# A change to a kernel

A Trainium2 kernel in Tile for eight cores. Each change is traced through the code before it is run; then its result is given, and at the end why.

## The inputs

From the reference program:

~~~python
D_MODEL = 1024
BATCH = 1
SEQ = 256
DEPTH = 1
DEC_BATCH = 1
DEC_SEQ = 1024
PAST_LEN = 128
N_META = 16
ATTN_WIDTH = D_MODEL // 2
POOL_WIDTH = D_MODEL // 2
MIX_WIDTH = ATTN_WIDTH + POOL_WIDTH
N_ATTN_HEADS = 4
ATTN_DV = ATTN_WIDTH // N_ATTN_HEADS
ATTN_DQK = ATTN_DV // 2
QK_COLS = N_ATTN_HEADS * 2 * ATTN_DQK
POOL_WINDOWS = (2, 4, 8, 16)
N_POOL_GROUPS = len(POOL_WINDOWS)
POOL_GROUP = POOL_WIDTH // N_POOL_GROUPS
IN_COLS = 2 * QK_COLS + ATTN_WIDTH + POOL_WIDTH
D_FF = 2816
N_BUCKETS = 32
MAX_DISTANCE = 128
Q_BLOCK = 128
EPS = 1e-6
kernel_name = "hymba_diffattn_pool_macaron_encoder"
_drawn_inputs = setup_float32
def setup_float32(seed: int = 0) -> dict:
    key = jax.random.key(0)
    ks = jax.random.split(key, 32)
    f32 = jnp.float32
    def nrm(k, shape, scale):
        return jax.random.normal(k, shape, f32) * scale
    def gain(k, shape):
        return 1.0 + 0.02 * jax.random.normal(k, shape, f32)
    return {
        "x_prompt": nrm(ks[0], (BATCH, SEQ, D_MODEL), 1.0),
        "x_sample": nrm(ks[1], (DEC_BATCH, DEC_SEQ, D_MODEL), 1.0),
        "meta_tokens": nrm(ks[2], (N_META, D_MODEL), 1.0),
        "rel_bias_table": nrm(ks[3], (N_BUCKETS, N_ATTN_HEADS), 0.5),
        "norm_ffn1": gain(ks[4], (DEPTH, D_MODEL)),
        "ffn1_w_gate": nrm(ks[5], (DEPTH, D_MODEL, D_FF), D_MODEL ** -0.5),
        "ffn1_w_up": nrm(ks[6], (DEPTH, D_MODEL, D_FF), D_MODEL ** -0.5),
        "ffn1_w_down": nrm(ks[7], (DEPTH, D_FF, D_MODEL), D_FF ** -0.5),
        "norm_mix": gain(ks[8], (DEPTH, D_MODEL)),
        "w_in": nrm(ks[9], (DEPTH, D_MODEL, IN_COLS), D_MODEL ** -0.5),
        "lambda_q1": nrm(ks[10], (DEPTH, ATTN_DQK), 0.1),
        "lambda_k1": nrm(ks[11], (DEPTH, ATTN_DQK), 0.1),
        "lambda_q2": nrm(ks[12], (DEPTH, ATTN_DQK), 0.1),
        "lambda_k2": nrm(ks[13], (DEPTH, ATTN_DQK), 0.1),
        "subln_gain": gain(ks[14], (DEPTH, ATTN_DV)),
        "pool_w": nrm(ks[15], (DEPTH, N_POOL_GROUPS, POOL_GROUP, POOL_GROUP), POOL_GROUP ** -0.5),
        "pool_scale": 1.0 + 0.1 * jax.random.normal(ks[16], (DEPTH, POOL_WIDTH), f32),
        "w_out": nrm(ks[17], (DEPTH, MIX_WIDTH, D_MODEL), MIX_WIDTH ** -0.5),
        "norm_ffn2": gain(ks[18], (DEPTH, D_MODEL)),
        "ffn2_w_gate": nrm(ks[19], (DEPTH, D_MODEL, D_FF), D_MODEL ** -0.5),
        "ffn2_w_up": nrm(ks[20], (DEPTH, D_MODEL, D_FF), D_MODEL ** -0.5),
        "ffn2_w_down": nrm(ks[21], (DEPTH, D_FF, D_MODEL), D_FF ** -0.5),
        "norm_final": gain(ks[22], (D_MODEL,)),
    }
def setup_float32(seed=0):
    import zlib
    import numpy as np
    out = dict(_drawn_inputs(seed))
    spreads = {}
    factors = {'norm_ffn1': 5.617,
     'norm_mix': 2.991,
     'lambda_q1': 200.0,
     'subln_gain': 119.135,
     'norm_ffn2': 25.93,
     'norm_final': 22.502,
     'lambda_q2': 64.0,
     'lambda_k2': 33.496,
     'pool_scale': 7.147}
    for name, (base, spread) in spreads.items():
        noise = np.random.default_rng([zlib.crc32(name.encode()), seed]).standard_normal(out[name].shape)
        drawn = base * np.exp(spread * noise) if base else spread * noise
        out[name] = __import__('jax').numpy.asarray(drawn.astype(out[name].dtype))
    for name, factor in factors.items():
        out[name] = (out[name] * factor).astype(out[name].dtype)
    return out
def setup_inputs():
    return {k: jnp.asarray(v).astype(jnp.bfloat16) for k, v in setup_float32(0).items()}
~~~

## The kernel

This version passes the check below. Lines that stand in the diff are not repeated here, as marked.

~~~python
import math
import numpy as np
import concourse.bass as bass
import concourse.tile as tile
from concourse import mybir
BF = mybir.dt.bfloat16
FH = mybir.dt.float16
F32 = mybir.dt.float32
AF = mybir.ActivationFunctionType
ALU = mybir.AluOpType
PSUM = bass.MemoryType.PSUM
# ... lines 12 to 17 stand in the diff
MSCALE = 2.0 ** -6
def input_shard_spec():
    return {
        "x_sample": (None, CORES8, None),
        "x_prompt": (None, CORES8, None),
        "meta_tokens": (CORES8, None),
    }
def _bucket(rel):
    ret = np.where(rel > 0, 16, 0)
    n = np.abs(rel)
    nf = np.maximum(n, 1).astype(np.float32)
    large = 8 + (np.log(nf / np.float32(8)) / np.float32(math.log(16.0)) * np.float32(8)).astype(np.int32)
    large = np.minimum(large, 15)
    return ret + np.where(n < 8, n, large)
def _onehot():
    rel = np.arange(NLINE) - 1039
    b = _bucket(rel)
    return (b[None, :] == np.arange(32)[:, None]).astype(np.float32)
def _counts():
    out = np.zeros((8, 4, NQ), np.float32)
    for r in range(8):
        for g, w in enumerate((2, 4, 8, 16)):
            for base, n, length, lo in ((16 + 128 * r, 128, 1040, 0), (16 + 32 * r, 32, 272, 128)):
                pos = base + np.arange(n)
                c = np.clip(pos + w // 2, 0, length) - np.clip(pos - w // 2, 0, length)
                out[r, g, lo:lo + n] = 1.0 / c
    return out.reshape(8, 4 * NQ)
def kernel(tc, ins, outs):
    nc = tc.nc
    act, dve, pe, pool, sp = nc.scalar, nc.vector, nc.tensor, nc.gpsimd, nc.sync
    def bcast_mid(ap, n):
        return ap
    with tc.tile_pool(name="const", bufs=1) as cp, tc.tile_pool(name="gu", bufs=10) as gup, tc.tile_pool(
        name="dn", bufs=4
    ) as dnp, tc.tile_pool(name="work", bufs=1) as wk, tc.tile_pool(
# ... lines 53 to 71 stand in the diff
            u = gup.tile([128, 8, 256], BF, name="wu", tag="w")
            for t, nm in ((g, pref + "_w_gate"), (u, pref + "_w_up")):
                sp.dma_start(out=t[:], in_=ins[nm][0].rearrange("(k p) f -> p k f", p=128)[:, :, c * 256:(c + 1) * 256])
            return g, u
        def load_dn(pref, c):
            t = dnp.tile([128, 22, 256], BF, name="wd")
            sp.dma_start(out=t[:], in_=ins[pref + "_w_down"][0].rearrange("(f p) d -> p f d", p=128)[:, :, c * 256:(c + 1) * 256])
            return t
        idf = cp.tile([128, 128], FH, name="idf")
        idb = cp.tile([128, 128], BF, name="idb")
        for t in (idf, idb):
            pool.memset(t[:], 1.0)
            pool.affine_select(out=t[:], in_=t[:], pattern=[[-1, 128]], compare_op=ALU.is_equal, fill=0.0, base=0, channel_multiplier=1)
        idr = cp.tile([128, 128], BF, name="idr")
        pool.memset(idr[:], 1.0)
# ... lines 87 to 95 stand in the diff
        for i, nm in enumerate(("lambda_q1", "lambda_k1", "lambda_q2", "lambda_k2")):
            pool.dma_start(out=lamv[:, i, :], in_=ins[nm][:, :].to_broadcast([128, 64]))
        oneh = nc.inline_tensor(_onehot().astype(np.float32), name="bucket_onehot")
        cnts = nc.inline_tensor(_counts(), name="pool_counts")
        tab = cp.tile([32, 4], BF, name="tab")
        pool.dma_start(out=tab[:], in_=ins["rel_bias_table"][:, :])
        rc = cp.tile([128, 4, NQ], F32, name="rc")
        pool.dma_start(out=rc[:].rearrange("p g t -> p (g t)"), in_=cnts[bass.ds(pid, 1), :].to_broadcast([128, 4 * NQ]))
        pw = cp.tile([128, 4, 128], BF, name="pw")
        pool.dma_start(out=pw[:], in_=ins["pool_w"][0].rearrange("g c d -> c g d"))
        xT = wk.tile([128, 8, NR], BF, name="xT")
        xn = wk.tile([128, 8, NR], FH, name="xn")
        with tc.tile_pool(name="ps0", bufs=2, space=PSUM) as pp:
            pv = pp.tile([128, 38], BF, name="pv")
            pe.transpose(pv[:, 0:37], vecs[0:37, :], idb[0:37, 0:37])
            dve.tensor_copy(gv[:, 0:37], pv[:, 0:37])
            sq2 = wk.tile([128, 2, 1024], BF, name="sq2", tag="kall")
            xh2 = wk.tile([128, 2, 1024], FH, name="xh2", tag="vall")
# ... lines 114 to 120 stand in the diff
                act.activation(rs[:n], lg[:n], AF.Exp, scale=-0.5)
                xh = xh2[:, i, :]
                dve.tensor_scalar(out=xh[:n], in0=t[:n], scalar1=rs[:n], scalar2=None, op0=ALU.mult)
                pt = pp.tile([128, 8, 128], FH, name="pt")
                for k in range(8):
                    pe.transpose(pt[:, k, 0:n], xh[:n, k * 128:(k + 1) * 128], idf[:n, :n])
                for k in range(8):
                    dve.tensor_scalar(out=xn[:, k, c0:c0 + n], in0=pt[:, k, 0:n], scalar1=gv[:, G1 + k:G1 + k + 1], scalar2=None, op0=ALU.mult)
            for t, n, c0 in ((xs, 128, 0), (xp, 34, 128)):
                pt = pp.tile([128, 8, 128], BF, name="ptb")
                for k in range(8):
                    pe.transpose(pt[:, k, 0:n], t[:n, k * 128:(k + 1) * 128], idb[:n, :n])
                act.activation(xT[:, :, c0:c0 + n], pt[:, :, 0:n], AF.Copy)
        oh = wk.tile([32, NLINE], BF, name="oh", tag="kall")
        pool.dma_start(out=oh[:], in_=oneh[:, :])
        Wb = cp.tile([128, 4, 1040], BF, name="Wb")
        Wp = cp.tile([128, 272], BF, name="Wp")
        line = nc.dram_tensor("bias_line", [4, NLINE], BF)
        lineS = nc.dram_tensor("bias_line_s", [4, 1168], BF)
        lineP = nc.dram_tensor("bias_line_p", [4, 304], BF)
        lsb = wk.tile([4, NLINE], BF, name="lsb", tag="vall")
        for i in range(0, NLINE, 512):
            n = min(512, NLINE - i)
            pl = psl.tile([128, 512], F32, name="pl")
            pe.matmul(pl[0:4, 0:n], lhsT=tab[:], rhs=oh[:, i:i + n], start=True, stop=True)
            dve.tensor_copy(lsb[:, i:i + n], pl[0:4, 0:n])
        pool.dma_start(out=line[:, :], in_=lsb[:])
        pool.dma_start(out=lineS[:, :], in_=line[:, bass.ds(pid * (-128) + 896, 1168)])
        pool.dma_start(out=lineP[:, :], in_=line[:, bass.ds(pid * (-32) + 992, 304)])
        Wr = wk.tile([128, 4, 1040], BF, name="Wr", tag="vall")
        Wpr = wk.tile([128, 272], BF, name="Wpr")
        pool.dma_start(out=Wr[:], in_=bass.AP(lineS, 0, [[1, 128], [1168, 4], [1, 1040]]))
        for b in range(4):
            pool.dma_start(out=Wpr[32 * b:32 * b + 32, :], in_=bass.AP(lineP, (3 - b) * 304, [[1, 32], [1, 272]]))
        for h in range(5):
            for lo, n, to in ((0, 16, 1024), (16, 512, 0), (528, 512, 512)) if h < 4 else ((0, 16, 256), (16, 256, 0)):
                pl = psl.tile([128, 512], F32, name="pl")
                rhs, dst = (Wr[:, h, lo:lo + n], Wb[:, h, to:to + n]) if h < 4 else (Wpr[:, lo:lo + n], Wp[:, to:to + n])
                pe.matmul(pl[:, 0:n], lhsT=idr[:], rhs=rhs, start=True, stop=True)
                dve.tensor_copy(dst, pl[:, 0:n])
        coef = cp.tile([128, 2], F32, name="coef")
        epso = cp.tile([128, 1], F32, name="epso")
        lp = cp.tile([128, 2, 64], F32, name="lp")
        lsum = cp.tile([128, 2], F32, name="lsum")
        lam = cp.tile([128, 3], F32, name="lam")
        dve.tensor_tensor(out=lp[:], in0=lamv[:, 0::2, :], in1=lamv[:, 1::2, :], op=ALU.mult)
        dve.tensor_reduce(out=lsum[:], in_=lp[:], axis=mybir.AxisListType.X, op=ALU.add)
        le = cp.tile([128, 2], F32, name="le")
        act.activation(le[:], lsum[:], AF.Exp)
        dve.scalar_tensor_tensor(out=lam[:, 0:1], in0=le[:, 0:1], scalar=0.2, in1=le[:, 1:2], op0=ALU.add, op1=ALU.subtract)
        act.activation(lam[:, 2:3], lam[:, 0:1], AF.Abs)
        dve.tensor_scalar(out=lam[:, 1:2], in0=lam[:, 2:3], scalar1=1.0, scalar2=None, op0=ALU.add)
# ... lines 173 to 225 stand in the diff
        pT = wk.tile([128, 4, NR], FH, name="pT")
        hsrc = wk.tile([128, 4, 34], FH, name="hsrc")
        q0 = wk.tile([128, 4, NQ], FH, name="q0")
        q1 = wk.tile([128, 4, NQ], FH, name="q1")
        dve.memset(q0[64:128], 0.0)
        dve.memset(q1[0:64], 0.0)
        kall = wk.tile([128, 8, 4, NR], FH, name="kall")
        vall = wk.tile([128, 8, 512], FH, name="vall")
        vpa = [wk.tile([128, 512], FH, name=f"vpa{j}") for j in range(2)]
        vma = wk.tile([16, 512], FH, name="vma")
        hall = wk.tile([128, 10, 4, 34], FH, name="hall")
        dve.memset(hall[:, 9], 0.0)
        with tc.tile_pool(name="psp", bufs=4, space=PSUM) as pp, tc.tile_pool(name="psv", bufs=2, space=PSUM) as pv:
            ph = [pp.tile([128, NR], F32, name="pk") for _ in range(4)]
            for k in range(8):
                for h in range(4):
                    pe.matmul(ph[h][:], lhsT=wk_[h // 2][:, k, h % 2 * 128:h % 2 * 128 + 128], rhs=un[:, k, :], start=k == 0, stop=k == 7)
            for h in range(4):
                if h % 2:
                    act.activation(kT[:, h, :], ph[h][:], AF.Copy)
                else:
                    dve.tensor_copy(kT[:, h, :], ph[h][:])
            for t, n, c0 in ((vs, 128, 0), (vp, 34, 128)):
                pvv = pv.tile([128, 512], F32, name="pv")
                for j in range(2):
                    for k in range(8):
                        pe.matmul(pvv[0:n, j * 256:(j + 1) * 256], lhsT=un[:, k, c0:c0 + n], rhs=wv_[j][:, k, :], start=k == 0, stop=k == 7)
                act.activation(t[0:n, :], pvv[0:n, :], AF.Copy)
            for g in range(4):
                pk = pp.tile([128, NR], F32, name="pk")
                for k in range(8):
                    pe.matmul(pk[:], lhsT=wp_[g // 2][:, k, g % 2 * 128:g % 2 * 128 + 128], rhs=un[:, k, :], start=k == 0, stop=k == 7)
                dve.tensor_copy(pT[:, g, :], pk[:])
            for a, b in ((0, 0), (8, 120), (16, 128), (24, 152)):
                dve.tensor_copy(hsrc[:, :, a:a + 8], pT[:, :, b:b + 8])
            dve.tensor_copy(hsrc[:, :, 32:34], pT[:, :, 160:162])
            for h in range(4):
                pk = pp.tile([128, NR], F32, name="pk")
                for k in range(8):
                    pe.matmul(pk[:, 0:NQ], lhsT=wq_[h // 2][:, k, h % 2 * 128:h % 2 * 128 + 128], rhs=un[:, k, 0:NQ], start=k == 0, stop=k == 7)
                act.activation(q0[0:64, h, :], pk[0:64, 0:NQ], AF.Copy, scale=0.125)
                dve.tensor_scalar(out=q1[64:128, h, :], in0=pk[64:128, 0:NQ], scalar1=0.125, scalar2=None, op0=ALU.mult)
            lst = [
                (kall[:], kT[:], "R p h t -> S p R h t"),
                (vall[:], vs[:], "R p f -> S p R f"),
                (vpa[0][:], vp[0:16, :], "R p f -> S (R p) f"),
                (vpa[1][:], vp[16:32, :], "R p f -> S (R p) f"),
                (vma[:], vp[32:34, :], "R p f -> S (R p) f"),
                (hall[:, 1:9], hsrc[:], "R p g t -> S p R g t"),
            ]
            with tc.collective(replica_groups=GROUPS, shared_outs=[d for d, _, _ in lst], sems=len(lst)) as cc:
                for i, (d, s, pat) in enumerate(lst):
                    cc.remote_dma_broadcast_einops(d, s, remote_sem=cc.sems[i], repeat=pat)
                for i, (d, s, pat) in enumerate(lst):
                    cc.wait_inc(cc.sems[i], 16, acquire=[d])
        st = wk.tile([128, 4, 192], F32, name="st")
        pool.tensor_copy(hall[:, 0, :, 8:16].rearrange("p g (r m) -> p g r m", r=4), hall[:, 5:9, :, 32:34].rearrange("p r g m -> p g r m"))
        pool.tensor_copy(hall[:, 0, :, 24:32], hall[:, 0, :, 8:16])
        pool.tensor_copy(st[:, :, 8:136], pT[:, :, 0:128])
        pool.tensor_copy(st[:, :, 152:184], pT[:, :, 128:160])
        for a, d, b in ((0, 0, 8), (136, 2, 0), (144, 0, 24), (184, 2, 16)):
            pool.tensor_copy(st[:, :, a:a + 8], hall[:, bass.ds(pid + d, 1), :, b:b + 8].squeeze(1))
        pooled = wk.tile([128, 4, NQ], FH, name="pooled")
        cur, width = st, 192
        for g, w in enumerate((2, 4, 8, 16)):
            half = w // 2
            nw = width - half
            nx = wk.tile([128, 4, 192], F32, name=f"pl{g}", tag=f"pl{g % 2}")
            pool.tensor_tensor(out=nx[:, g:4, 0:nw], in0=cur[:, g:4, 0:nw], in1=cur[:, g:4, half:half + nw], op=ALU.add)
            cur, width = nx, nw
            tmp = wk.tile([128, NQ], F32, name="ptmp")
            pool.tensor_tensor(out=tmp[:, 0:128], in0=nx[:, g, 8 - half:136 - half], in1=rc[:, g, 0:128], op=ALU.mult)
            pool.tensor_tensor(out=tmp[:, 128:160], in0=nx[:, g, 152 - half:184 - half], in1=rc[:, g, 128:160], op=ALU.mult)
# ... lines 299 to 316 stand in the diff
                dve.tensor_tensor(out=al[:], in0=al[:], in1=coef[:], op=ALU.mult)
# ... lines 318 to 324 stand in the diff
                for b0 in range(0, len(blocks), 4):
                    bl = blocks[b0:b0 + 4]
                    pa = pA.tile([128, 4, 128], F32, name="pa")
                    for i, (lo, n) in enumerate(bl):
                        for c in range(2):
                            pe.matmul(pa[0:n, i, :], lhsT=Ps[c][:, lo:lo + n], rhs=dg[c][:], start=c == 0, stop=c == 1)
                    full = sum(1 for _, n in bl if n == 128)
                    for i0, i1, n in ((0, full, 128), (full, len(bl), 16)):
                        if i1 > i0:
                            if (b0 // 4) % 2:
# ... lines 335 to 340 stand in the diff
                for c, q in enumerate((q0, q1)):
                    S = pS.tile([128, 2, 512], F32, name="S")
                    for b in range(2):
# ... lines 344 to 443 stand in the diff
~~~

## The check

Each version is built for the chip and then run in the instruction-level simulator with its race detector on. The run must end, and the outputs must be finite and agree with the reference within bounds. A version can fail by a data race, a semaphore race, a deadlock, NaN or inf, wrong values, a read of memory that it has not written, or a refusal by the build. The simulator fills memory that was never written with NaN and refuses most reads of bytes that still belong to an earlier tile. Tile gives a tile its slot at its first write; tiles of one tag take their slots in the order in which the code first writes them, while other ready work may be reordered; a deadlock over slots is found when the kernel is built.

## Change 1, to the kernel above

~~~diff
--- before.py
+++ after.py
@@ -12,6 +12,8 @@
 CORES8 = ("core_a", "core_b", "hbm")
 GROUPS = [list(range(8))]
 EPS = 1e-6
+LNEXP = "natural_log_exp_and_others"
+SILU = "silu_and_others"
 NR = 162
 NQ = 160
 NLINE = 2304
@@ -53,19 +55,20 @@
         name="rot", bufs=2
     ) as rot:
         pid = pool.partition_id()
-        psl_cm = tc.tile_pool(name="psl", bufs=2, space=PSUM)
+        psl_cm = tc.tile_pool(name="psl", bufs=1, space=PSUM)
         psl = psl_cm.__enter__()
         xs = wk.tile([128, 1024], BF, name="xs")
         xp = wk.tile([34, 1024], BF, name="xp")
         sp.dma_start(out=xs[:], in_=ins["x_sample"][0])
-        sp.dma_start(out=xp[0:32, :], in_=ins["x_prompt"][0])
-        sp.dma_start(out=xp[32:34, :], in_=ins["meta_tokens"][:, :])
+        act.dma_start(out=xp[0:32, :], in_=ins["x_prompt"][0])
+        act.dma_start(out=xp[32:34, :], in_=ins["meta_tokens"][:, :])
+        act.preload_act_table_set(LNEXP)
         vecs = cp.tile([38, 128], BF, name="vecs")
         vrows = [("norm_ffn1", 8), ("norm_mix", 8), ("norm_ffn2", 8), ("norm_final", 8), ("subln_gain", 1), ("pool_scale", 4)]
         o = 0
         for name, n in vrows:
             src = ins[name][:] if len(ins[name].shape) == 1 else ins[name][0]
-            act.dma_start(out=vecs[o:o + n, :], in_=src.rearrange("(k p) -> k p", p=128))
+            pool.dma_start(out=vecs[o:o + n, :], in_=src.rearrange("(k p) -> k p", p=128))
             o += n
         def load_gu(pref, c):
             g = gup.tile([128, 8, 256], BF, name="wg", tag="w")
@@ -87,9 +90,11 @@
         pool.affine_select(out=idr[:], in_=idr[:], pattern=[[1, 128]], compare_op=ALU.is_equal, fill=0.0, base=-127, channel_multiplier=1)
         ones = cp.tile([128, 128], BF, name="ones")
         dve.memset(ones[:], 1.0)
+        warm = psl.tile([128, 512], F32, name="pl")
+        for _ in range(40):
+            pe.matmul(warm[:, 0:128], lhsT=ones[:], rhs=ones[:], start=True, stop=True)
         epsc = cp.tile([128, 1], F32, name="epsc")
         dve.memset(epsc[:], EPS)
-        act.preload_act_table_set("natural_log_exp_and_others")
         gv = cp.tile([128, 38], F32, name="gv")
         G1, G2, G3, G4, GS, GP = 0, 8, 16, 24, 32, 33
         lamv = cp.tile([128, 4, 64], BF, name="lamv")
@@ -114,7 +119,10 @@
             for i, (t, n, c0) in enumerate(((xs, 128, 0), (xp, 34, 128))):
                 sq = sq2[:, i, :]
                 ss = rot.tile([128, 1], F32, name="ssx")
-                act.activation(sq[:n], t[:n], AF.Square, accum_out=ss[:n])
+                if i == 0:
+                    act.activation(sq[:n], t[:n], AF.Square, accum_out=ss[:n])
+                else:
+                    dve.tensor_tensor_reduce(out=sq[:n], in0=t[:n], in1=t[:n], scale=1.0, scalar=0.0, op0=ALU.mult, op1=ALU.add, accum_out=ss[:n])
                 lg = rot.tile([128, 1], F32, name="lgx")
                 act.activation(lg[:n], ss[:n], AF.Ln, bias=epsc[:n], scale=1.0 / 1024)
                 rs = rot.tile([128, 1], F32, name="rsx")
@@ -173,53 +181,63 @@
         dve.reciprocal(out=coef[:, 0:1], in_=lam[:, 1:2])
         dve.scalar_tensor_tensor(out=coef[:, 1:2], in0=lam[:, 0:1], scalar=-1.0, in1=coef[:, 0:1], op0=ALU.mult, op1=ALU.mult)
         dve.scalar_tensor_tensor(out=epso[:], in0=coef[:, 0:1], scalar=EPS, in1=coef[:, 0:1], op0=ALU.mult, op1=ALU.mult)
-        def ffn(pref, src, resid, gcol, n, dst, nxt, dns):
-            m = wk.tile([128, 22, n], FH, name="m")
-            with tc.tile_pool(name="psg" + pref, bufs=3, space=PSUM) as pp, tc.tile_pool(
-                name="psd" + pref, bufs=2, space=PSUM
-            ) as pd, tc.tile_pool(name="pss" + pref, bufs=1, space=PSUM) as pq:
-                for c in range(11):
-                    wg, wu = load_gu(pref, c)
-                    for j in range(2):
-                        f = 2 * c + j
-                        ps = pp.tile([128, 2, n], F32, name="psgu")
-                        for i, w in enumerate((wg, wu)):
-                            for k in range(8):
-                                pe.matmul(ps[:, i, :], lhsT=w[:, k, j * 128:(j + 1) * 128], rhs=src[:, k, 0:n], start=k == 0, stop=k == 7)
-                        sg = rot.tile([128, n], F32, name="sg")
-                        act.activation(sg[:], ps[:, 0, :], AF.Silu)
-                        dve.scalar_tensor_tensor(out=m[:, f, :], in0=ps[:, 1, :], scalar=MSCALE, in1=sg[:], op0=ALU.mult, op1=ALU.mult)
-                pss = pq.tile([128, n], F32, name="pss")
-                for c in range(4):
-                    wd = dns[c] if dns else load_dn(pref, c)
-                    for j in range(2):
-                        d = 2 * c + j
-                        ps = pd.tile([128, n], F32, name="psd")
-                        for f in range(22):
-                            pe.matmul(ps[:], lhsT=wd[:, f, j * 128:(j + 1) * 128], rhs=m[:, f, :], start=f == 0, stop=f == 21)
-                        dve.scalar_tensor_tensor(out=dst[:, d, 0:n], in0=ps[:], scalar=0.5 / MSCALE, in1=resid[:, d, 0:n], op0=ALU.mult, op1=ALU.add)
-                        sq = rot.tile([128, n], BF, name="sqh")
-                        act.activation(sq[:], dst[:, d, 0:n], AF.Square)
-                        pe.matmul(pss[:], lhsT=ones[:], rhs=sq[:], start=d == 0, stop=d == 7)
-                finish_norm(pss, dst, gcol, n, nxt)
+        def ffn_up(pref, src, n, m, pp):
+            last = None
+            for c in range(11):
+                w = load_gu(pref, c)
+                ps = [[pp.tile([128, n], F32, name="psgu") for _ in range(2)] for _ in range(2)]
+                order = [(k, j, i) for k in range(8) for j in range(2) for i in range(2)] if c == 0 else [
+                    (k, j, i) for j in range(2) for i in range(2) for k in range(8)]
+                for k, j, i in order:
+                    pe.matmul(ps[j][i][:], lhsT=w[i][:, k, j * 128:(j + 1) * 128], rhs=src[:, k, 0:n], start=k == 0, stop=k == 7)
+                for j in range(2):
+                    sg = rot.tile([128, n], F32, name="sg")
+                    last = act.activation(sg[:], ps[j][0][:], AF.Silu)
+                    dve.scalar_tensor_tensor(out=m[:, 2 * c + j, :], in0=ps[j][1][:], scalar=MSCALE, in1=sg[:], op0=ALU.mult, op1=ALU.mult)
+            with tc.issue_after(last.ins):
+                act.preload_act_table_set(LNEXP)
+        def ffn_down(wd, d, m, resid, dst, n, pd):
+            j = d % 2
+            ps = pd.tile([128, n], F32, name="psd")
+            for f in range(22):
+                pe.matmul(ps[:], lhsT=wd[:, f, j * 128:(j + 1) * 128], rhs=m[:, f, :], start=f == 0, stop=f == 21)
+            dve.scalar_tensor_tensor(out=dst[:, d, 0:n], in0=ps[:], scalar=0.5 / MSCALE, in1=resid[:, d, 0:n], op0=ALU.mult, op1=ALU.add)
+            sq = rot.tile([128, n], BF, name="sqh")
+            act.activation(sq[:], dst[:, d, 0:n], AF.Square)
+            return sq
         def finish_norm(pss, dst, gcol, n, nxt):
             lg = rot.tile([128, n], F32, name="lgh")
-            act.activation(lg[:], pss[:], AF.Ln, bias=epsc[:], scale=1.0 / 1024)
+            act.activation(lg[:], pss if isinstance(pss, bass.AP) else pss[:], AF.Ln, bias=epsc[:], scale=1.0 / 1024)
             rs = rot.tile([128, n], F32, name="rsh")
-            act.activation(rs[:], lg[:], AF.Exp, scale=-0.5)
+            last = act.activation(rs[:], lg[:], AF.Exp, scale=-0.5)
             for d in range(8):
                 dve.scalar_tensor_tensor(out=nxt[:, d, 0:n], in0=dst[:, d, 0:n], scalar=gv[:, gcol + d:gcol + d + 1], in1=rs[:], op0=ALU.mult, op1=ALU.mult)
+            return last
+        gs8 = cp.tile([128, 1], F32, name="gs8")
+        dve.tensor_scalar(out=gs8[:], in0=gv[:, GS:GS + 1], scalar1=0.8, scalar2=None, op0=ALU.mult)
         h1 = wk.tile([128, 8, NR], F32, name="h1")
         un = wk.tile([128, 8, NR], FH, name="un")
-        ffn("ffn1", xn, xT, G2, NR, h1, un, None)
+        m = wk.tile([128, 22, NR], FH, name="m")
+        with tc.tile_pool(name="psg1", bufs=4, space=PSUM) as pp, tc.tile_pool(name="psd1", bufs=2, space=PSUM) as pd, tc.tile_pool(
+            name="pss1", bufs=1, space=PSUM
+        ) as pq:
+            ffn_up("ffn1", xn, NR, m, pp)
+            pss = pq.tile([128, NR], F32, name="pss")
+            for d in range(8):
+                if d % 2 == 0:
+                    wd = load_dn("ffn1", d // 2)
+                sq = ffn_down(wd, d, m, xT, h1, NR, pd)
+                pe.matmul(pss[:], lhsT=ones[:], rhs=sq[:], start=d == 0, stop=d == 7)
+            finish_norm(pss, h1, G2, NR, un)
         psl_cm.__exit__(None, None, None)
+        after_exchange = []
         def load_cols(nm, c):
             t = gup.tile([128, 8, 256], BF, name="wc", tag="w")
-            sp.dma_start(out=t[:], in_=ins[nm][0].rearrange("(k p) f -> p k f", p=128)[:, :, c * 256:(c + 1) * 256])
+            ld = sp.dma_start(out=t[:], in_=ins[nm][0].rearrange("(k p) f -> p k f", p=128)[:, :, c * 256:(c + 1) * 256])
+            if nm == "w_out":
+                after_exchange.append(ld)
             return t
         wk_, wv_, wp_, wq_ = [[load_cols("w_in", 2 * c + j) for j in range(2)] for c in (1, 2, 3, 0)]
-        wo = [load_cols("w_out", c) for c in range(4)]
-        dn2 = [load_dn("ffn2", c) for c in range(4)]
         kT = wk.tile([128, 4, NR], FH, name="kT")
         vs = wk.tile([128, 512], FH, name="vs")
         vp = wk.tile([34, 512], FH, name="vp")
@@ -299,18 +317,12 @@
             pool.tensor_tensor(out=pooled[:, g, :], in0=tmp[:], in1=pT[:, g, 0:NQ], op=ALU.subtract)
         mix = wk.tile([128, 8, NQ], FH, name="mix", tag="un")
         oT = wk.tile([128, 4, NQ], F32, name="oT")
+        h2 = wk.tile([128, 8, NQ], F32, name="h2")
+        xn2 = wk.tile([128, 8, NQ], FH, name="xn2", tag="xn")
+        wo, dn2 = [], []
         with tc.tile_pool(name="psS", bufs=2, space=PSUM) as pS, tc.tile_pool(name="psM", bufs=1, space=PSUM) as pM, tc.tile_pool(
             name="psA", bufs=2, space=PSUM
         ) as pA, tc.tile_pool(name="psO", bufs=1, space=PSUM) as pO, tc.tile_pool(name="att", bufs=2) as at:
-            sm = pM.tile([128, 8, 16], F32, name="sm")
-            for h in range(4):
-                for c, q in enumerate((q0, q1)):
-                    pe.matmul(sm[:, 2 * h + c, :], lhsT=q[:, h, 0:128], rhs=kall[:, :, h, 160:162], start=True, stop=True)
-            po = pO.tile([128, 4, 128], F32, name="po")
-            def softmax(L, n, mx, P, pout, s):
-                nm = at.tile([128, 1], F32, name="nm")
-                dve.tensor_scalar(out=nm[:], in0=mx, scalar1=-1.0, scalar2=None, op0=ALU.mult)
-                act.activation(pout, L, AF.Exp, bias=nm[:], accum_out=s)
             def diags(s):
                 al = at.tile([128, 2], F32, name="al")
                 dve.reciprocal(out=al[:], in_=s[:])
@@ -318,7 +330,7 @@
                 dg = []
                 for c in range(2):
                     t = at.tile([128, 128], FH, name=f"dg{c}")
-                    dve.tensor_scalar(out=t[:], in0=idf[:], scalar1=al[:, c:c + 1], scalar2=None, op0=ALU.mult)
+                    pool.tensor_scalar(out=t[:], in0=idf[:], scalar1=al[:, c:c + 1], scalar2=None, op0=ALU.mult)
                     dg.append(t)
                 return dg
             def turn(Ps, dg, blocks, aT):
@@ -335,6 +347,43 @@
                                 dve.tensor_copy(aT[0:n, b0 + i0:b0 + i1, :], pa[0:n, i0:i1, :])
                             else:
                                 act.activation(aT[0:n, b0 + i0:b0 + i1, :], pa[0:n, i0:i1, :], AF.Copy)
+            S = pS.tile([128, 2, 512], F32, name="S")
+            Ps = []
+            s = at.tile([128, 2], F32, name="s")
+            for c, q in enumerate((q0, q1)):
+                for h in range(4):
+                    pe.matmul(S[32 * h:32 * h + 32, c, 0:256].rearrange("p (r j) -> p r j", r=8), lhsT=q[:, h, 128:160], rhs=kall[:, :, h, 128:160], start=True, stop=True, tile_position=(0, 32 * h))
+                    pe.matmul(S[32 * h:32 * h + 32, c, 256:272], lhsT=q[:, h, 128:160], rhs=kall[:, :, h, 160:162], start=True, stop=True, tile_position=(0, 32 * h))
+            sm = pM.tile([128, 8, 16], F32, name="sm")
+            for h in range(4):
+                for c, q in enumerate((q0, q1)):
+                    pe.matmul(sm[:, 2 * h + c, :], lhsT=q[:, h, 0:128], rhs=kall[:, :, h, 160:162], start=True, stop=True)
+            for c in range(2):
+                L = at.tile([128, 1040], F32, name="L")
+                mm = at.tile([128, 2], F32, name="mm")
+                first = dve.tensor_tensor_reduce(out=L[:, 0:272], in0=S[:, c, 0:272], in1=Wp[:], scale=-1.0, scalar=3.0e38, op0=ALU.add, op1=ALU.min, accum_out=mm[:, 0:1])
+                P = at.tile([128, 272], FH, name=f"Pp{c}")
+                sc = at.tile([128, 2], F32, name="sc")
+                act.activation(P[:, 0:256].rearrange("p (j r q) -> p r j q", j=2, r=8), L[:, 0:256].rearrange("p (r j q) -> p r j q", j=2, r=8), AF.Exp, bias=mm[:, 0:1], scale=-1.0, accum_out=sc[:, 0:1])
+                act.activation(P[:, 256:272], L[:, 256:272], AF.Exp, bias=mm[:, 0:1], scale=-1.0, accum_out=sc[:, 1:2])
+                dve.tensor_tensor(out=s[:, c:c + 1], in0=sc[:, 0:1], in1=sc[:, 1:2], op=ALU.add)
+                Ps.append(P)
+                if c == 0:
+                    wo = [load_cols("w_out", i) for i in range(4)]
+                    dn2 = [load_dn("ffn2", i) for i in range(4)]
+                    for ld in after_exchange:
+                        tc.add_manual_dep(ld.ins, first.ins.name, mybir.DependencyInfo(mybir.DependencyClass.Sync, mybir.DependencyReason.DATA), reason="prefetch behind the exchange")
+            dg = diags(s)
+            aTp = at.tile([128, 3, 128], FH, name="aTp")
+            turn(Ps, dg, [(0, 128), (128, 128), (256, 16)], aTp)
+            def prompt_pv():
+                pop = pA.tile([128, 4, 128], F32, name="pa")
+                for h in range(4):
+                    for j in range(2):
+                        pe.matmul(pop[:, h, 0:32], lhsT=vpa[j][:, h * 128:(h + 1) * 128], rhs=aTp[:, j, 32 * h:32 * h + 32], start=j == 0, stop=False)
+                    pe.matmul(pop[:, h, 0:32], lhsT=vma[:, h * 128:(h + 1) * 128], rhs=aTp[0:16, 2, 32 * h:32 * h + 32], start=False, stop=True)
+                act.activation(oT[:, :, 128:160], pop[:, :, 0:32], AF.Copy)
+            po = pO.tile([128, 4, 128], F32, name="po")
             for h in range(4):
                 Ps = []
                 s = at.tile([128, 2], F32, name="s")
@@ -344,100 +393,123 @@
                         pe.matmul(S[:, b, :].rearrange("p (r j) -> p r j", r=4), lhsT=q[:, h, 0:128], rhs=kall[:, 4 * b:4 * b + 4, h, 0:128], start=True, stop=True)
                     L = at.tile([128, 1040], F32, name="L")
                     mm = at.tile([128, 2], F32, name="mm")
-                    dve.tensor_tensor_reduce(out=L[:, 1024:1040], in0=sm[:, 2 * h + c, :], in1=Wb[:, h, 1024:1040], scale=1.0, scalar=-3.0e38, op0=ALU.add, op1=ALU.max, accum_out=mm[:, 0:1])
-                    dve.tensor_tensor_reduce(out=L[:, 0:1024], in0=S[:].rearrange("p b j -> p (b j)"), in1=Wb[:, h, 0:1024], scale=1.0, scalar=mm[:, 0:1], op0=ALU.add, op1=ALU.max, accum_out=mm[:, 1:2])
+                    dve.tensor_tensor_reduce(out=L[:, 1024:1040], in0=sm[:, 2 * h + c, :], in1=Wb[:, h, 1024:1040], scale=-1.0, scalar=3.0e38, op0=ALU.add, op1=ALU.min, accum_out=mm[:, 0:1])
+                    dve.tensor_tensor_reduce(out=L[:, 0:1024], in0=S[:].rearrange("p b j -> p (b j)"), in1=Wb[:, h, 0:1024], scale=-1.0, scalar=mm[:, 0:1], op0=ALU.add, op1=ALU.min, accum_out=mm[:, 1:2])
                     P = at.tile([128, 1040], FH, name=f"P{c}")
-                    softmax(L[:], 1040, mm[:, 1:2], P, P[:], s[:, c:c + 1])
+                    act.activation(P[:], L[:], AF.Exp, bias=mm[:, 1:2], scale=-1.0, accum_out=s[:, c:c + 1])
                     Ps.append(P)
                 dg = diags(s)
                 aT = at.tile([128, 9, 128], FH, name="aT")
                 turn(Ps, dg, [(128 * i, 128) for i in range(8)] + [(1024, 16)], aT)
+                if h == 0:
+                    prompt_pv()
                 for b in range(8):
                     pe.matmul(po[:, h, :], lhsT=vall[:, b, h * 128:(h + 1) * 128], rhs=aT[:, b, :], start=b == 0, stop=False)
                 pe.matmul(po[:, h, :], lhsT=vma[:, h * 128:(h + 1) * 128], rhs=aT[0:16, 8, :], start=False, stop=True)
                 act.activation(oT[:, h, 0:128], po[:, h, :], AF.Copy)
-            S = pS.tile([128, 2, 512], F32, name="S")
-            Ps = []
-            s = at.tile([128, 2], F32, name="s")
-            for c, q in enumerate((q0, q1)):
-                for h in range(4):
-                    pe.matmul(S[32 * h:32 * h + 32, c, 0:256].rearrange("p (r j) -> p r j", r=8), lhsT=q[:, h, 128:160], rhs=kall[:, :, h, 128:160], start=True, stop=True, tile_position=(0, 32 * h))
-                    pe.matmul(S[32 * h:32 * h + 32, c, 256:272], lhsT=q[:, h, 128:160], rhs=kall[:, :, h, 160:162], start=True, stop=True, tile_position=(0, 32 * h))
-                L = at.tile([128, 1040], F32, name="L")
-                mm = at.tile([128, 2], F32, name="mm")
-                dve.tensor_tensor_reduce(out=L[:, 0:272], in0=S[:, c, 0:272], in1=Wp[:], scale=1.0, scalar=-3.0e38, op0=ALU.add, op1=ALU.max, accum_out=mm[:, 0:1])
-                P = at.tile([128, 1040], FH, name=f"P{c}")
-                softmax(L[:, 0:272], 272, mm[:, 0:1], P, P[:, 0:272], s[:, c:c + 1])
-                P2 = at.tile([128, 272], FH, name=f"Pp{c}")
-                pool.tensor_copy(P2[:, 0:256].rearrange("p (j r q) -> p j r q", j=2, r=8), P[:, 0:256].rearrange("p (r j q) -> p j r q", j=2, r=8))
-                pool.tensor_copy(P2[:, 256:272], P[:, 256:272])
-                Ps.append(P2)
-            dg = diags(s)
-            aT = at.tile([128, 9, 128], FH, name="aT")
-            turn(Ps, dg, [(0, 128), (128, 128), (256, 16)], aT)
-            pop = pM.tile([128, 4, 32], F32, name="pop", tag="sm")
-            for h in range(4):
-                for j in range(2):
-                    pe.matmul(pop[:, h, :], lhsT=vpa[j][:, h * 128:(h + 1) * 128], rhs=aT[:, j, 32 * h:32 * h + 32], start=j == 0, stop=False)
-                pe.matmul(pop[:, h, :], lhsT=vma[:, h * 128:(h + 1) * 128], rhs=aT[0:16, 2, 32 * h:32 * h + 32], start=False, stop=True)
-            act.activation(oT[:, :, 128:160], pop[:], AF.Copy)
-        with tc.tile_pool(name="psn", bufs=1, space=PSUM) as pn, tc.tile_pool(name="psw", bufs=3, space=PSUM) as pw_:
-            for h in range(4):
                 sq = rot.tile([128, NQ], BF, name="sqo")
                 act.activation(sq[:], oT[:, h, :], AF.Square)
-                pso = pw_.tile([128, NQ], F32, name="pwo")
-                pe.matmul(pso[:], lhsT=ones[:], rhs=sq[:], start=True, stop=True)
+                pso = pA.tile([128, 4, 128], F32, name="pa")
+                pso = pso[:].rearrange("p a b -> p (a b)")[:, 0:NQ]
+                pe.matmul(pso, lhsT=ones[:], rhs=sq[:], start=True, stop=True)
                 lg = rot.tile([128, NQ], F32, name="lgo")
-                act.activation(lg[:], pso[:], AF.Ln, bias=epso[:], scale=1.0 / 128)
+                act.activation(lg[:], pso, AF.Ln, bias=epso[:], scale=1.0 / 128)
                 rs = rot.tile([128, NQ], F32, name="rso")
                 act.activation(rs[:], lg[:], AF.Exp, scale=-0.5)
-                tm = rot.tile([128, NQ], F32, name="tmo")
-                dve.scalar_tensor_tensor(out=tm[:], in0=oT[:, h, :], scalar=gv[:, GS:GS + 1], in1=rs[:], op0=ALU.mult, op1=ALU.mult)
-                dve.tensor_scalar(out=mix[:, h, :], in0=tm[:], scalar1=0.8, scalar2=None, op0=ALU.mult)
-            for g in range(4):
-                pg = pw_.tile([128, NQ], F32, name="pwo")
-                pe.matmul(pg[:], lhsT=pw[:, g, :], rhs=pooled[:, g, :], start=True, stop=True)
-                dve.tensor_scalar(out=mix[:, 4 + g, :], in0=pg[:], scalar1=gv[:, GP + g:GP + g + 1], scalar2=None, op0=ALU.mult)
-            h2 = wk.tile([128, 8, NQ], F32, name="h2")
-            xn2 = wk.tile([128, 8, NQ], FH, name="xn2", tag="xn")
-            pss = pn.tile([128, NQ], F32, name="pss2")
-            for d in range(8):
-                ps = pw_.tile([128, NQ], F32, name="pwo")
-                for i, k in enumerate((4, 5, 6, 7, 0, 1, 2, 3)):
-                    pe.matmul(ps[:], lhsT=wo[d // 2][:, k, d % 2 * 128:d % 2 * 128 + 128], rhs=mix[:, k, :], start=i == 0, stop=i == 7)
-                dve.tensor_tensor(out=h2[:, d, :], in0=ps[:], in1=h1[:, d, 0:NQ], op=ALU.add)
-                sq = rot.tile([128, NQ], BF, name="sqh")
-                act.activation(sq[:], h2[:, d, :], AF.Square)
-                pe.matmul(pss[:], lhsT=ones[:], rhs=sq[:], start=d == 0, stop=d == 7)
-            finish_norm(pss, h2, G3, NQ, xn2)
+                dve.scalar_tensor_tensor(out=mix[:, h, :], in0=oT[:, h, :], scalar=gs8[:], in1=rs[:], op0=ALU.mult, op1=ALU.mult)
+                if h == 2:
+                    for g in range(4):
+                        pg = pA.tile([128, 4, 128], F32, name="pa")
+                        pg = pg[:].rearrange("p a b -> p (a b)")[:, 0:NQ]
+                        pe.matmul(pg, lhsT=pw[:, g, :], rhs=pooled[:, g, :], start=True, stop=True)
+                        dve.tensor_scalar(out=mix[:, 4 + g, :], in0=pg, scalar1=gv[:, GP + g:GP + g + 1], scalar2=None, op0=ALU.mult)
+            pss = pO.tile([128, 4, 128], F32, name="pss2", tag="po")
+            pss = pss[:].rearrange("p a b -> p (a b)")[:, 0:NQ]
+            for d0 in (0, 4):
+                tiles = [pS.tile([128, 2, 512], F32, name="S") for _ in range(2)]
+                pw_ = [tiles[i // 2][:, i % 2, 0:NQ] for i in range(4)]
+                for ks in ((4, 5, 6, 7, 0, 1, 2), (3,)):
+                    for i in range(4):
+                        d = d0 + i
+                        for k in ks:
+                            pe.matmul(pw_[i], lhsT=wo[d // 2][:, k, d % 2 * 128:d % 2 * 128 + 128], rhs=mix[:, k, :], start=k == 4, stop=k == 3)
+                for i in range(4):
+                    d = d0 + i
+                    dve.tensor_tensor(out=h2[:, d, :], in0=pw_[i], in1=h1[:, d, 0:NQ], op=ALU.add)
+                    sq = rot.tile([128, NQ], BF, name="sqh")
+                    act.activation(sq[:], h2[:, d, :], AF.Square)
+                    pe.matmul(pss, lhsT=ones[:], rhs=sq[:], start=d == 0, stop=d == 7)
+            rsl = finish_norm(pss, h2, G3, NQ, xn2)
+            with tc.issue_after(rsl.ins):
+                act.preload_act_table_set(SILU)
         h3 = wk.tile([128, 8, NQ], F32, name="h3", tag="h1")
-        yT = wk.tile([128, 8, NQ], BF, name="yT", tag="xT")
-        ffn("ffn2", xn2, h2, G4, NQ, h3, yT, dn2)
-        ys = wk.tile([128, 1024], BF, name="ys", tag="xs")
-        yp = wk.tile([32, 1024], BF, name="yp", tag="xp")
-        with tc.tile_pool(name="pst", bufs=2, space=PSUM) as pp:
-            for c in range(2):
-                for t, n, c0 in ((ys, 128, 0), (yp, 32, 128)):
-                    pt = pp.tile([128, 512], BF, name="pty")
-                    for k in range(4):
-                        pe.transpose(pt[0:n, k * 128:(k + 1) * 128], yT[:, 4 * c + k, c0:c0 + n], idb[:])
-                    dve.tensor_copy(t[0:n, 512 * c:512 * c + 512], pt[0:n, :])
-            ysa = [wk.tile([128, 8, 512], BF, name=f"ysa{c}", tag=("kall", "vall")[c]) for c in range(2)]
-            ypa = [wk.tile([128, 1024], BF, name=f"ypa{j}", tag=("pl0", "pl1")[j]) for j in range(2)]
-            lst = [
-                (ysa[0][:], ys[:, 0:512], "R p f -> S p R f"),
-                (ysa[1][:], ys[:, 512:1024], "R p f -> S p R f"),
-                (ypa[0][:], yp[0:16, :], "R p f -> S (R p) f"),
-                (ypa[1][:], yp[16:32, :], "R p f -> S (R p) f"),
-            ]
-            with tc.collective(replica_groups=GROUPS, shared_outs=[d for d, _, _ in lst], sems=len(lst)) as cc:
-                for i, (d, s, pat) in enumerate(lst):
-                    cc.remote_dma_broadcast_einops(d, s, remote_sem=cc.sems[i], repeat=pat)
-                for i, (d, s, pat) in enumerate(lst):
-                    cc.wait_inc(cc.sems[i], 16, acquire=[d])
-        os_ = outs[1][0].rearrange("(r p) f -> p r f", p=128)
-        for c in range(2):
-            sp.dma_start(out=os_[:, :, 512 * c:512 * c + 512], in_=ysa[c][:])
-        op_ = outs[0][0].rearrange("(r j p) f -> j r p f", j=2, p=16)
-        for j in range(2):
-            act.dma_start(out=op_[j], in_=ypa[j][:])
+        m2 = wk.tile([128, 22, NQ], FH, name="m2", tag="m")
+        with tc.tile_pool(name="fin", bufs=1) as fp, tc.tile_pool(name="psg2", bufs=4, space=PSUM) as pp, tc.tile_pool(
+            name="psd2", bufs=2, space=PSUM
+        ) as pd, tc.tile_pool(name="pss2", bufs=1, space=PSUM) as pq:
+            ys = fp.tile([128, 1026], BF, name="ys")
+            yp = fp.tile([32, 1026], BF, name="yp")
+            ysa = fp.tile([128, 8, 1026], BF, name="ysa")
+            ypa = [fp.tile([128, 1026], BF, name=f"ypa{j}") for j in range(2)]
+            ffn_up("ffn2", xn2, NQ, m2, pp)
+            ssn = [pq.tile([128, 1], F32, name=f"ssn{i}") for i in range(2)]
+            with tc.collective(replica_groups=GROUPS, shared_outs=[ysa[:], ypa[0][:], ypa[1][:]], sems=8) as cc:
+                nb = 0
+                waits = []
+                def send(dst, src, pat):
+                    nonlocal nb
+                    cc.remote_dma_broadcast_einops(dst, src, remote_sem=cc.sems[nb], repeat=pat)
+                    waits.append((nb, dst))
+                    nb += 1
+                for c in range(4):
+                    pts = pd.tile([128, 2, 128], BF, name="pts", tag="psd")
+                    ptp = pd.tile([128, 2, 128], BF, name="ptp", tag="psd")
+                    sqs, zs = [], []
+                    for j in range(2):
+                        d = 2 * c + j
+                        sq = ffn_down(dn2[c], d, m2, h2, h3, NQ, pd)
+                        z = rot.tile([128, NQ], BF, name="z")
+                        act.activation(z[:], h3[:, d, :], AF.Copy, scale=gv[:, G4 + d:G4 + d + 1])
+                        pe.matmul(ssn[0][:], lhsT=sq[:, 0:128], rhs=ones[:, 0:1], start=d == 0, stop=d == 7)
+                        pe.matmul(ssn[1][0:32, :], lhsT=sq[:, 128:160], rhs=ones[:, 0:1], start=d == 0, stop=d == 7)
+                        zs.append(z)
+                    for j in range(2):
+                        pe.transpose(pts[:, j, :], zs[j][:, 0:128], idb[:])
+                        pe.transpose(ptp[0:32, j, :], zs[j][:, 128:160], idb[:])
+                    lo = 256 * c
+                    dve.tensor_copy(ys[:, lo:lo + 256].rearrange("p (a b) -> p a b", a=2), pts[:])
+                    dve.tensor_copy(yp[:, lo:lo + 256].rearrange("p (a b) -> p a b", a=2), ptp[0:32])
+                    if c < 3:
+                        send(ysa[:, :, lo:lo + 256], ys[:, lo:lo + 256], "R p f -> S p R f")
+                    if c == 2:
+                        for j in range(2):
+                            send(ypa[j][:, 0:768], yp[16 * j:16 * j + 16, 0:768], "R p f -> S (R p) f")
+                for ps, t, n in ((ssn[0], ys, 128), (ssn[1], yp, 32)):
+                    lg = rot.tile([128, 1], F32, name="lgx")
+                    act.activation(lg[:n], ps[0:n, :], AF.Ln, bias=epsc[:n], scale=1.0 / 1024)
+                    rs = rot.tile([128, 1], F32, name="rsx")
+                    act.activation(rs[:n], lg[:n], AF.Exp, scale=-0.5)
+                    dve.tensor_copy(t[0:n, 1024:1025], rs[:n])
+                    dve.tensor_tensor(out=t[0:n, 1025:1026], in0=rs[:n], in1=t[0:n, 1024:1025], op=ALU.subtract)
+                send(ysa[:, :, 768:1026], ys[:, 768:1026], "R p f -> S p R f")
+                for j in range(2):
+                    send(ypa[j][:, 768:1026], yp[16 * j:16 * j + 16, 768:1026], "R p f -> S (R p) f")
+                for i, dst in waits:
+                    cc.wait_inc(cc.sems[i], 16, acquire=[dst])
+            os_ = outs[1][0].rearrange("(r p) f -> p r f", p=128)
+            rsa = fp.tile([128, 8], F32, name="rsa")
+            dve.tensor_tensor(out=rsa[:], in0=ysa[:, :, 1024], in1=ysa[:, :, 1025], op=ALU.add)
+            for r in range(8):
+                sc = rsa[:, r:r + 1]
+                if r % 4 == 2:
+                    act.activation(ysa[:, r, 0:1024], ysa[:, r, 0:1024], AF.Copy, scale=sc)
+                else:
+                    dve.tensor_scalar(out=ysa[:, r, 0:1024], in0=ysa[:, r, 0:1024], scalar1=sc, scalar2=None, op0=ALU.mult)
+                if r % 2:
+                    sp.dma_start(out=os_[:, r - 1:r + 1, :], in_=ysa[:, r - 1:r + 1, 0:1024])
+            op_ = outs[0][0].rearrange("(r j p) f -> j r p f", j=2, p=16)
+            for j in range(2):
+                rsp = fp.tile([128, 1], F32, name=f"rsp{j}")
+                dve.tensor_tensor(out=rsp[:], in0=ypa[j][:, 1024:1025], in1=ypa[j][:, 1025:1026], op=ALU.add)
+                dve.tensor_scalar(out=ypa[j][:, 0:1024], in0=ypa[j][:, 0:1024], scalar1=rsp[:], scalar2=None, op0=ALU.mult)
+                act.dma_start(out=op_[j], in_=ypa[j][:, 0:1024])
~~~

### Trace

1. Hunks in order.
 - Constants LNEXP and SILU.
 - Pool `psl` drops to bufs=1. `xp` loads move to the ACT queue and `vecs` loads to Pool. The table preload moves earlier.
 - 40 `warm` matmuls write a `pl` tile.
 - Sum of squares for `xp` moves to DVE.
 - `ffn` splits into `ffn_up` and `ffn_down`; new `gs8`, `m`, and pools psg1(4)/psd1(2)/pss1(1). `wo` and `dn2` loads move later.
 - Attention: prompt part first, logits negated with min, dg on Pool, new `aTp` and `sc`, sub-norm inside the head loop, output projection in `S` tiles, `pss2` on tag po.
 - End: pool `fin`, tag psd shared by three tiles, a collective with 8 semaphores around the down projection, and a late scale by columns 1024 and 1025.

2. PSUM banks.
 - Start: psl 1, ps0 three names × 2 = 6; total 7.
 - FFN1: 4+2+1 plus psl 1 = 8.
 - Attention: `S` is 4096 bytes, two banks × 2 = 4; sm 1, pa 2, po 1 = 8.
 - FFN2: psgu 4, tag psd 2, `ssn0` and `ssn1` 2 = 8; psl closed before.
 These four phases fit the 8 banks.

3. SBUF, bytes per partition, at the attention peak.
 - const: five 256-byte squares 1280, lamv 512, rc 2560, pw 1024, Wb 8320, Wp 544, lp 512, small 208 = 14960.
 - gu 10×4096 = 40960; dn 4×11264 = 45056.
 - work: xs/xp 4096, xT/xn 5184, kall 10368, vall 8320, Wpr 544, h1 5184, un 2592, m 7128, kT 1296, vs/vp 2048, pT 1296, hsrc 272, q0/q1 2560, vpa 2048, vma 1024, hall 2720, st 3072, pooled 1280, pl0/pl1 6144, ptmp 640, oT 2560, h2 5120 = 75496.
 - rot 2×4200 = 8400.
 - att: L 4160, P0/P1 4160, Pp 1088, dg 512, aT 2304, aTp 768, small 32 = 13024, ×2 = 26048.
 Sum 210920. Rounding each tile up to 32 bytes adds about 820, near 211740, under about 208 KiB. The old version summed to about 210012: `tmo` left, `aTp` and `z` came. `fin` holds 16416+4×2052+40 = 24664, less than the att space it follows.

4. Warm-up. `ones` is set by `dve.memset(ones[:], 1.0)` before the matmuls read it. With one slot, the first bias-line `pl` waits for the last warm matmul, and later `pl` tiles alternate matmul and copy. No tile holds the slot while waiting on a later one.

5. DVE sum of squares: inputs `t[:34]`, bf16 in SBUF, both the same AP; accumulator F32. `ss` feeds the same Ln. Legal, same value.

6. `ffn_up`: for c=0 the order k, j, i interleaves four groups. Could one start flag clear another's bits? `ps` holds four separate tiles, one bank each, so no. First writes go 00, 01, 10, 11, as created. At c=1 the four slots return after the Silu and the multiply. At c=10, `last` is the final Silu, and `issue_after` only adds order on ACT. In FFN1 `pss` collects d=0..7 in its own bank while psd rotates.

7. Moved loads. `wo` is filled inside `if c == 0:` and first read in the projection; `dn2` likewise before FFN2. Tag w order remains wc, wo, then FFN2's wg and wu. `add_manual_dep(ld.ins, first.ins.name, ...)`: could it close a cycle? If loads wait on `first`, `first` needs only S and Wp. If the arrow runs the other way, the loads need slots freed by FFN1 and `w_in` matmuls, which do not need `first`. Neither direction closes a cycle.

8. Negated softmax. Old: L=S+W, max, exp(L−max). New: with `scale=-1.0` applied to the sum, L=−(S+W), `mm`=min=−max, and `AF.Exp, bias=mm, scale=-1.0` gives exp(S+W−max). The seed 3.0e38 suits min, and the second reduce is seeded by `mm[:, 0:1]`. The result rests on scale multiplying the sum rather than in0 alone; the Trainium skill does not say. This is the one semantic risk.

9. Prompt permutation: both views are [128,8,2,16]; key (r,j,q) at 32r+16j+q goes to 128j+16r+q, the row order of `vpa[j]`. Columns 256:272 are meta. `sc` holds both partial sums and DVE adds them. `prompt_pv` reads aTp, written by `turn` earlier, and 32 columns at 32h; meta reads only `aTp[0:16, 2]`, the rows written. It fills `oT[:, :, 128:160]` at h=0, before the first Square of `oT[:, h, :]`.

10. dg on Pool: idf and al are in SBUF, output FH in SBUF, so the ban on PSUM for Pool is met. `diags` reads `s` after both columns are written.

11. Slots of pa. Per head: three in `turn`, at h=0 one for pop, one for pso, at h=2 four for pg. Each is read by ACT or DVE without waiting on a later pa tile. `mix` rows 4..7 are ready at h=2; `pooled` was computed earlier.

12. Projection: `pw_[i]` are four different banks. The k order 4,5,6,7,0,1,2 then 3 makes `start=k == 4` first and `stop=k == 3` last, eight terms. The second pass d0=4 takes the S slots after the DVE adds. `pss2` takes po after the h=3 copy to oT. The result is an AP, and `finish_norm` takes it unsliced.

13. FFN2 end, c=0: pts and ptp are created first, but first writes run psd d=0, psd d=1, pts, ptp. Two slots: psd pair freed by their DVE adds, then pts and ptp coexist, freed by the copies to ys and yp, then c=1. No wait points forward, so no slot deadlock. `ssn[0]` and `ssn[1]` accumulate across c in different banks, so start flags do not meet. Only rows 0:32 of ssn1 and ptp are read, and those are written.

14. Collective. Sends: three ysa parts, two ypa at c=2, three at the end: nb runs 0..7, matching `sems=8`. Each semaphore has one broadcast and one wait of 16, as with the first exchange. Destination columns 0:256, 256:512, 512:768, 768:1026 and 0:768, 768:1026 are disjoint and complete. Could a fast core overwrite a slow core's att tiles in reused `fin` bytes? `shared_outs=[ysa[:], ypa[0][:], ypa[1][:]]` makes the tiles part of the collective's ready signals, which peers await. Writing ys column 1024 touches no bytes of the sends still in flight.

15. Final scale: hi is bf16(rs), lo the remainder, and rsa their F32 sum. z carries h3·gain, with ssn transposed to one value per token; scaling after the transpose equals the old norm. ACT Copy with an F32 [128,1] scale is a normal operand. In-place operands coincide exactly. Output pairs r−1, r go out at r=1,3,5,7, covering eight. ypa's 1024-column slice holds the elements in the old order.

16. Small algebra: gs8 is 0.8·gain, read from gv after its copy. Names `z`, `waits`, `nb`, `first` are all assigned before use. Set names cannot be checked against printed lines beyond the listed ones.

17. Weighing: no certain fault. The riskiest new access is the peers' early writes into `ysa` over former att bytes, closed by the `shared_outs` line. Remaining doubt: SBUF headroom near 1.2 KiB, the scale position, and the set name. The forecast is that the version passes.

Verdict before the run: it passes the check (chance of passing: 77 in 100).

### Result

The version passed the check.

## Why change 1 passed

A near version produced NaN or inf:

~~~text
concourse.bass_interp.WorkerFailure: Worker process crashed during simulation: 4 (exit code 1)
Worker 4 raised bass_rust.NonfiniteError: ys_1910 has 1 nan elements, 0.0030281007751937986%
~~~

From that version to this one:

~~~diff
--- before.py
+++ after.py
@@ -488,5 +488,8 @@
                     lg = rot.tile([128, 1], F32, name="lgx")
                     act.activation(lg[:n], ps[0:n, :], AF.Ln, bias=epsc[:n], scale=1.0 / 1024)
-                    act.activation(t[0:n, 1024:1026].bitcast(F32), lg[:n], AF.Exp, scale=-0.5)
+                    rs = rot.tile([128, 1], F32, name="rsx")
+                    act.activation(rs[:n], lg[:n], AF.Exp, scale=-0.5)
+                    dve.tensor_copy(t[0:n, 1024:1025], rs[:n])
+                    dve.tensor_tensor(out=t[0:n, 1025:1026], in0=rs[:n], in1=t[0:n, 1024:1025], op=ALU.subtract)
                 send(ysa[:, :, 768:1026], ys[:, 768:1026], "R p f -> S p R f")
                 for j in range(2):
@@ -495,6 +498,8 @@
                     cc.wait_inc(cc.sems[i], 16, acquire=[dst])
             os_ = outs[1][0].rearrange("(r p) f -> p r f", p=128)
+            rsa = fp.tile([128, 8], F32, name="rsa")
+            dve.tensor_tensor(out=rsa[:], in0=ysa[:, :, 1024], in1=ysa[:, :, 1025], op=ALU.add)
             for r in range(8):
-                sc = ysa[:, r, 1024:1026].bitcast(F32)
+                sc = rsa[:, r:r + 1]
                 if r % 4 == 2:
                     act.activation(ysa[:, r, 0:1024], ysa[:, r, 0:1024], AF.Copy, scale=sc)
@@ -505,4 +510,6 @@
             op_ = outs[0][0].rearrange("(r j p) f -> j r p f", j=2, p=16)
             for j in range(2):
-                dve.tensor_scalar(out=ypa[j][:, 0:1024], in0=ypa[j][:, 0:1024], scalar1=ypa[j][:, 1024:1026].bitcast(F32), scalar2=None, op0=ALU.mult)
+                rsp = fp.tile([128, 1], F32, name=f"rsp{j}")
+                dve.tensor_tensor(out=rsp[:], in0=ypa[j][:, 1024:1025], in1=ypa[j][:, 1025:1026], op=ALU.add)
+                dve.tensor_scalar(out=ypa[j][:, 0:1024], in0=ypa[j][:, 0:1024], scalar1=rsp[:], scalar2=None, op0=ALU.mult)
                 act.dma_start(out=op_[j], in_=ypa[j][:, 0:1024])
~~~

The place most easily broken is columns 1024 and 1025 of `ys` and `yp`, which carry the F32 norm factor inside BF tiles through the last broadcast. `dve.tensor_copy(t[0:n, 1024:1025], rs[:n])` and the subtract into `1025:1026` keep it right: they store a bf16 value and a bf16 remainder, both finite, and the receiver adds them into `rsa` and `rsp`.

The near version wrote the raw F32 through `t[0:n, 1024:1026].bitcast(F32)`. The low half of an F32 is arbitrary bits; where its eight exponent bits are all ones and the mantissa bits are not all zero, that half reads as a bf16 NaN although the F32 is finite. The message fits: 1 of 128 × 258 = 33024 elements is 0.0030281%, exactly the size of `ys[:, 768:1026]`. The access is therefore likely the last `send(ysa[:, :, 768:1026], ...)`; the message names only `ys_1910`, and worker 4.

The deciding rule is that, for most reads and for this send, elements stop the run when they are non-finite in the dtype of the view through which they are read, here bf16, since the send reads `ys` without a bitcast; the message fits it. On a chip a same-dtype DMA would move those bytes unchanged, so the near version would likely do no harm there: not run.

The trace in hindsight. The forecast was right. Step 15 decided it: "hi is bf16(rs), lo the remainder, and rsa their F32 sum". It shows that the values arrive, but does not ask whether the sent columns are finite as bf16, the point on which the near version failed.

Recounted: 210920 bytes, about 824 of rounding, 24664 for `fin`, eight sends and 8 banks all hold.

Step 8 rested on a guess about where `scale=-1.0` acts; the passing run settles that it multiplies the sum. The build accepts the set name left open in step 16, and the space of step 3 fits. Step 7 left the arrow of `add_manual_dep` open, and the result shows only that there is no cycle.

To carry over. When a change packs an F32 into two columns of a bf16 tile that is later sent as bf16, check each half as a bf16 number: raw low bits can be NaN to the simulator, while a rounded value and its remainder stay finite.
